# A change to a kernel

A Trainium2 kernel in Tile. Each change is traced through the code before it is run; then its result is given, and at the end why.

## The inputs

From the reference program:

~~~python
D_MODEL = 1024
BATCH = 1
SEQ = 512
DEPTH = 2
HEAD_DIM = 64
MOBA_HEADS = D_MODEL // (2 * HEAD_DIM)
MOBA_BLOCK = 256
MOBA_TOPK = 3
NSA_HEADS = D_MODEL // (2 * HEAD_DIM)
NSA_KV_GROUPS = 2
NSA_HEADS_PER_GROUP = NSA_HEADS // NSA_KV_GROUPS
NSA_CMP_BLOCK = 32
NSA_CMP_STRIDE = 16
NSA_CMP_HIDDEN = 256
NSA_SLC_BLOCK = 64
NSA_TOPN = 16
NSA_WINDOW = 512
NSA_FORCE_SCORE = 1e6
FOX_HEADS = D_MODEL // HEAD_DIM
D_FF = 4 * D_MODEL
REL_BUCKETS = 32
REL_MAX_DISTANCE = 1024
QUERY_BLOCK = 128
SEQ_ALIGN = MOBA_BLOCK
RMS_EPS = 1e-5
NEG_INF = -1e30
MOBA_W = MOBA_HEADS * HEAD_DIM
NSA_W = NSA_HEADS * HEAD_DIM
NSA_KV_W = NSA_KV_GROUPS * HEAD_DIM
EVEN_SPLITS = (MOBA_W, MOBA_W, MOBA_W, NSA_W) + (NSA_KV_W,) * 6 + (3 * NSA_HEADS,)
EVEN_IN = sum(EVEN_SPLITS)
FOX_W = FOX_HEADS * HEAD_DIM
ODD_SPLITS = (FOX_W, FOX_W, FOX_W, FOX_HEADS)
ODD_IN = sum(ODD_SPLITS)
N_BIAS_HEADS = MOBA_HEADS + NSA_HEADS
kernel_name = 'moba_nsa_fox_hybrid_trunk'
def setup_inputs(seed: int = 0) -> dict:
    key = jax.random.key(seed)
    ks = jax.random.split(key, 20)
    f32 = jnp.float32
    def nrm(k, shape, scale):
        return jax.random.normal(k, shape, f32) * scale
    n_even = (DEPTH + 1) // 2
    n_odd = DEPTH // 2
    cmp_in = NSA_CMP_BLOCK * HEAD_DIM
    return {
        'x': nrm(ks[0], (BATCH, SEQ, D_MODEL), 1.0),
        'rel_bias': nrm(ks[1], (REL_BUCKETS, N_BIAS_HEADS), 0.5),
        'mix_norm': 1.0 + nrm(ks[2], (DEPTH, D_MODEL), 0.02),
        'mlp_norm': 1.0 + nrm(ks[3], (DEPTH, D_MODEL), 0.02),
        'even_w_in': nrm(ks[4], (n_even, D_MODEL, EVEN_IN), D_MODEL ** -0.5),
        'even_w_out': nrm(ks[5], (n_even, MOBA_W + NSA_W, D_MODEL), (MOBA_W + NSA_W) ** -0.5),
        'cmp_pos_k': nrm(ks[6], (n_even, NSA_CMP_BLOCK, HEAD_DIM), 0.2),
        'cmp_pos_v': nrm(ks[7], (n_even, NSA_CMP_BLOCK, HEAD_DIM), 0.2),
        'cmp_k_w1': nrm(ks[8], (n_even, cmp_in, NSA_CMP_HIDDEN), cmp_in ** -0.5),
        'cmp_k_w2': nrm(ks[9], (n_even, NSA_CMP_HIDDEN, HEAD_DIM), NSA_CMP_HIDDEN ** -0.5),
        'cmp_v_w1': nrm(ks[10], (n_even, cmp_in, NSA_CMP_HIDDEN), cmp_in ** -0.5),
        'cmp_v_w2': nrm(ks[11], (n_even, NSA_CMP_HIDDEN, HEAD_DIM), NSA_CMP_HIDDEN ** -0.5),
        'odd_w_in': nrm(ks[12], (n_odd, D_MODEL, ODD_IN), D_MODEL ** -0.5),
        'odd_b_forget': 3.0 + nrm(ks[13], (n_odd, FOX_HEADS), 0.5),
        'odd_w_out': nrm(ks[14], (n_odd, FOX_W, D_MODEL), FOX_W ** -0.5),
        'mlp_w1': nrm(ks[15], (DEPTH, D_MODEL, D_FF), D_MODEL ** -0.5),
        'mlp_w2': nrm(ks[16], (DEPTH, D_FF, D_MODEL), D_FF ** -0.5),
        'final_norm': 1.0 + nrm(ks[17], (D_MODEL,), 0.02),
    }
def setup_inputs(seed=0):
    import zlib
    import numpy as np
    out = dict(_drawn_inputs(seed))
    spreads = {}
    factors = {'mix_norm': 5.896, 'cmp_pos_k': 8.0, 'final_norm': 2.875}
    for name, (base, spread) in spreads.items():
        noise = np.random.default_rng([zlib.crc32(name.encode()), seed]).standard_normal(out[name].shape)
        drawn = base * np.exp(spread * noise) if base else spread * noise
        out[name] = __import__('jax').numpy.asarray(drawn.astype(out[name].dtype))
    for name, factor in factors.items():
        out[name] = (out[name] * factor).astype(out[name].dtype)
    return out
~~~

## The kernel

This version passes the check below. Parts that the changes do not touch are left out, as marked.

~~~python
from contextlib import ExitStack
import concourse.bass as bass
import concourse.tile as tile
from concourse import mybir
from concourse.masks import make_identity
F32 = mybir.dt.float32
FR = mybir.dt.float32r
I32 = mybir.dt.int32
AF = mybir.ActivationFunctionType
ALU = mybir.AluOpType
AX = mybir.AxisListType
P = 128
S = 512
D = 1024
NT = S // P
KD = D // P
FF = 4096
HD = 64
NEG = -1e30
SCALE = HD ** -0.5
RMS_EPS = 1e-5
RSQRT_BITS = 0x5F3759DF - (1 << 22) - (1 << 31)
SEG = [0, 128, 384, 768]
PTW = 1280
BANKS = [(0, [(0, 0)]), (512, [(1, 0), (3, 384)]), (1024, [(2, 0)])]
PTOFF = {0: 0, 1: 512, 3: 896, 2: 1024}
BUCKET_START = list(range(16)) + [16, 21, 27, 35, 46, 59, 77, 99, 128, 166, 216, 280, 363, 470]
W_RAW = 1024
MIX0_LOW = "PDPDDPDDDDDPDPDDDPDPDPDPPPDDDPPPDPDPDPPDDDDDDPDDDDPDPPPPDDDPPDPDD"
FOX_LOW = "DDPDDDPPPDPDPDDDDPPDPDDDPDPDPDPDD"
MLP_LOW = "D"
MIX0_CMP = "c1 c0 b k h00 h01 h10 h11 q"
MIX0_ORDER = "b c0 k1 q1 n0 v1 v0 k0 n1 m1 c1 m0 k2 n2 o45 o0 n3 k3 m2 m3 o17 o6 o23"
FOX_ORDER = "v0 f k0 k1 k2 k3 p0 v1 k4 p1 p2 o01 k5 v3 v2 p3 k6 p4 p5 p6 k7 o23 o45 p7 o67"
class Trunk:
    def __init__(self, ctx, tc, I, out):
        self.ctx, self.tc, self.nc, self.I, self.out = ctx, tc, tc.nc, I, out
        self.n = 0
        self.pieces = 0
        self.phase = "D"
        e = ctx.enter_context
        PS = bass.MemoryType.PSUM
        self.const = e(tc.tile_pool(name="const", bufs=1))
        self.sm = e(tc.tile_pool(name="sm", bufs=8))
        self.vh = e(tc.tile_pool(name="vh", bufs=4))
        self.xtp = e(tc.tile_pool(name="xtp", bufs=1))
        self.raw = e(tc.tile_pool(name="raw", bufs=5))
        self.whl = e(tc.tile_pool(name="whl", bufs=3))
        self.ps = e(tc.tile_pool(name="ps", bufs=2, space=PS))
        self.dr = e(tc.tile_pool(name="dr", bufs=1, space=bass.MemoryType.DRAM))
        self.ident = self.const.tile([P, P], F32, name="ident")
        make_identity(self.nc, self.ident)
    def nm(self, s):
        self.n += 1
        return f"{s}_{self.n}"
    def psum(self, tag):
        return self.ps.tile([P, 512], F32, tag=tag, name=self.nm(tag))
    def split(self, srcs, shape, pool):
        nc = self.nc
        a, b = shape
        n = a * b
        raw = self.raw.tile([P, W_RAW], F32, tag="raw", name=self.nm("raw"))
        rv = raw[:, :n].rearrange("p (a b) -> p a b", a=a)
        for c0, c1, src in srcs:
            nc.sync.dma_start(rv[:, :, c0:c1], src)
        def parts(pin=False):
            hl = (pool or self.whl).tile([P, 2, W_RAW], FR, tag="whl", name=self.nm("whl"))
            i0 = nc.scalar.activation(hl[:, 0, :n], raw[:, :n], AF.Copy)
            eng = nc.gpsimd if self.phase[self.pieces % len(self.phase)] == "P" else nc.vector
            self.pieces += 1
            i1 = eng.tensor_tensor(hl[:, 1, :n], raw[:, :n], hl[:, 0, :n].bitcast(F32), op=ALU.subtract)
            if pin:
                self.tc.keep_in_program_order(i0)
                self.tc.keep_in_program_order(i1)
            hv = hl[:, :, :n].rearrange("p t (a b) -> p t a b", a=a)
            return [(hv[:, 0, i], hv[:, 1, i]) for i in range(a)]
        return parts
    def load_cols(self, w, ranges):
        v = w.rearrange("(k p) c -> p k c", p=P)
# ... lines 80 to 82 left out
        for k0 in range(0, v.shape[1], step):
            k1 = min(k0 + step, v.shape[1])
            srcs, c = [], 0
            for lo, hi in ranges:
                srcs.append((c, c + hi - lo, v[:, k0:k1, lo:hi]))
                c += hi - lo
            calls.append(self.split(srcs, (k1 - k0, n), None))
        return calls
    def cols(self, w, ranges):
        return [pair for call in self.load_cols(w, ranges) for pair in call()]
    def rows(self, w, r0, n, pool=None):
        out = []
        for k in range(n):
            v = w[r0 + k * P:r0 + (k + 1) * P, :].rearrange("(k p) c -> p k c", p=P)
            out += self.split([(0, D, v)], (1, D), pool)()
        return out
    def mm3(self, ps, ahl, bhl, first, last):
        mm = self.nc.tensor.matmul
        mm(ps, ahl[0], bhl[0], start=first, stop=False)
        mm(ps, ahl[0], bhl[1], start=False, stop=False)
        mm(ps, ahl[1], bhl[0], start=False, stop=last)
    def proj_t(self, ps, w, c0, x, halves=False, part=None):
        for a, b in ([part] if part else [(0, 512)]):
            for k in range(KD):
                wk = (w[k][0][:, c0:c0 + P], w[k][1][:, c0:c0 + P])
                xk = (x[0][:, k, a:b], x[1][:, k, a:b])
                self.mm3(ps[:, a:b], wk, xk, k == 0, k == KD - 1)
    def proj_n(self, ps, w, n, x, t):
        for k in range(KD):
            wk = (w[k][0][:, :n], w[k][1][:, :n])
            xk = (x[0][:, k, t * P:(t + 1) * P], x[1][:, k, t * P:(t + 1) * P])
            self.mm3(ps[:, :n], xk, wk, k == 0, k == KD - 1)
    def bcast_row(self, tile_ap, row):
        src = bass.AP(tensor=row.tensor, offset=row.offset, ap=[[0, P], [1, D]])
        self.nc.sync.dma_start(tile_ap, src)
    def inv_rms(self, h, cuts, sq_out):
        nc = self.nc
        st = self.sm.tile([P, 8], F32, tag="nrm", name=self.nm("nrm"))
        m, y, u = (st[:, i:i + 1] for i in range(3))
        sq = [st[:, 3 + i:4 + i] for i in range(len(cuts) - 1)]
        for i, q in enumerate(sq):
            nc.scalar.activation(sq_out(i), h[:, cuts[i]:cuts[i + 1]], AF.Square, accum_out=q)
        ssq = sq[0]
        for q in sq[1:]:
            nc.vector.tensor_tensor(m, ssq, q, op=ALU.add)
            ssq = m
        nc.vector.tensor_scalar(m, ssq, 0.5 / D, 0.5 * RMS_EPS, op0=ALU.mult, op1=ALU.add)
        nc.vector.tensor_scalar(y.bitcast(I32), m.bitcast(I32), 1, None, op0=ALU.logical_shift_right)
        nc.vector.tensor_scalar(y.bitcast(I32), y.bitcast(I32), -1, RSQRT_BITS, op0=ALU.mult, op1=ALU.add)
        for _ in range(3):
            nc.vector.scalar_tensor_tensor(u, y, m, y, op0=ALU.mult, op1=ALU.mult)
            nc.vector.scalar_tensor_tensor(y, u, -1.5, y, op0=ALU.add, op1=ALU.mult)
        return y
    def norm(self, h, dst, g):
        y = self.inv_rms(h, (0, D), lambda i: dst)
        for c in (slice(0, D // 2), slice(D // 2, D)):
            self.nc.vector.scalar_tensor_tensor(dst[:, c], h[:, c], y, g[:, c], op0=ALU.mult, op1=ALU.mult)
    def row_tile(self, row, name):
        g = self.raw.tile([P, W_RAW], F32, tag="raw", name=self.nm(name))[:, :D]
        self.bcast_row(g, row)
        return g
    def norm_t(self, hs, g, after=None, pool=None, plain=False):
        nc = self.nc
        xhi = self.xtp.tile([P, KD, S], FR, tag="xhi", name=self.nm("xhi"))
        xlo = self.xtp.tile([P, KD, S], FR, tag="xlo", name=self.nm("xlo"))
        for t in range(NT):
            if pool is None:
                xn = self.raw.tile([P, W_RAW], F32, tag="raw", name=self.nm("xn"))
            else:
                xn = pool.tile([P, PTW], F32, tag="P", name=self.nm("xn"))[:, :D]
            if plain:
                for c in (slice(0, D // 2), slice(D // 2, D)):
                    nc.vector.tensor_tensor(xn[:, c], hs[t][:, c], g[:, c], op=ALU.mult)
            else:
                self.norm(hs[t], xn, g)
            if t == 0 and after is not None:
                after()
            for j in range(2):
                pt = self.psum("pt")
                for i in range(4):
                    k = 4 * j + i
                    nc.tensor.transpose(pt[:, i * P:(i + 1) * P], xn[:, k * P:(k + 1) * P], self.ident)
                pv = pt.rearrange("p (k c) -> p k c", k=4)
                dh = xhi[:, 4 * j:4 * j + 4, t * P:(t + 1) * P]
                dl = xlo[:, 4 * j:4 * j + 4, t * P:(t + 1) * P]
                self.x_act = nc.scalar.activation(dh, pv, AF.Copy)
                self.x_dve = nc.vector.tensor_tensor(dl, pv, dh.bitcast(F32), op=ALU.subtract)
        return xhi, xlo
    def sub(self, out, ps, hi, scale=None):
        if scale is None:
            self.nc.vector.tensor_tensor(out, ps, hi.bitcast(F32), op=ALU.subtract)
        else:
            self.nc.vector.scalar_tensor_tensor(out, ps, scale, hi.bitcast(F32), op0=ALU.mult, op1=ALU.subtract)
    def round(self, out, src):
        self.nc.gpsimd.tensor_scalar(out, src, 1.0, 1.0, op0=ALU.mult, op1=ALU.mult)
    def softmax(self, passes, band, gate):
        nc = self.nc
        pt = self.pP.tile([P, PTW], F32, tag="P", name=self.nm("P"))
        st = self.sm.tile([P, 3, 4], F32, tag="sst", name=self.nm("sst"))
        for qi in range(NT):
            w = P * (qi + 1)
            ps = self.psum("s")
            for i, (q, k) in enumerate(passes):
                nc.tensor.matmul(ps[:, :w], q[:, qi * P:(qi + 1) * P], k[:, :w],
                                 start=i == 0, stop=i == len(passes) - 1)
            seg = pt[:, SEG[qi]:SEG[qi] + w]
            mn, sm, r = (st[:, a, qi:qi + 1] for a in range(3))
            nc.vector.tensor_tensor_reduce(seg, ps[:, :w], band[:, S - w:S], 1.0, 3e38, ALU.add, ALU.min, mn)
            nc.scalar.activation(seg, seg, AF.Exp, bias=mn, scale=-1.0, accum_out=sm)
            nc.vector.reciprocal(r, sm)
            nc.gpsimd.tensor_scalar(seg, seg, r, 1.0 if gate is None else gate[:, qi:qi + 1], op0=ALU.mult, op1=ALU.mult)
        return pt
    def transpose_p(self, p):
        nc = self.nc
        hi = self.pPT.tile([P, PTW], FR, tag="PTh", name=self.nm("PTh"))
        lo = self.pPT.tile([P, PTW], FR, tag="PTl", name=self.nm("PTl"))
        for off, js in BANKS:
            pt = self.psum("pt")
            w = 0
            for j, c in js:
                for qi in range(j, NT):
                    a = SEG[qi] + j * P
                    b = c + (qi - j) * P
                    nc.tensor.transpose(pt[:, b:b + P], p[:, a:a + P], self.ident)
                    w = max(w, b + P)
            nc.scalar.activation(hi[:, off:off + w], pt[:, :w], AF.Copy)
            nc.vector.tensor_tensor(lo[:, off:off + w], pt[:, :w], hi[:, off:off + w].bitcast(F32), op=ALU.subtract)
        return hi, lo
    def pv(self, po, pt, vs, first, last):
        mm = self.nc.tensor.matmul
        js = [0, 1, 3, 2]
        for i, j in enumerate(js):
            w = S - j * P
            o = PTOFF[j]
            mm(po[:, j * P:], vs[j], pt[0][:, o:o + w], start=first and i == 0, stop=False)
            mm(po[:, j * P:], vs[j], pt[1][:, o:o + w], start=False, stop=last and i == 3)
    def combine(self, po, o, lower):
        a, b = (slice(0, HD), slice(HD, P)) if lower else (slice(HD, P), slice(0, HD))
        self.nc.scalar.activation(o[a], po[b], AF.Copy)
        self.nc.vector.tensor_tensor(o[a], po[a], o[a], op=ALU.add)
    def split_o(self, o):
        hl = self.pO.tile([P, 2, S], FR, tag="O", name=self.nm("O"))
        self.round(hl[:, 0], o)
        self.nc.gpsimd.tensor_tensor(hl[:, 1], o, hl[:, 0].bitcast(F32), op=ALU.subtract)
        return hl
    def out_proj(self, w, pairs, os, hs):
        nc = self.nc
        wc = [self.rows(w, P * i, 1)[0] for i in pairs]
        for t in range(NT):
            for n in range(2):
                ps = self.psum("acc")
                for k, o in enumerate(os):
                    self.mm3(ps, (o[:, 0, t * P:(t + 1) * P], o[:, 1, t * P:(t + 1) * P]),
                             (wc[k][0][:, n * 512:(n + 1) * 512], wc[k][1][:, n * 512:(n + 1) * 512]),
                             k == 0, k == len(os) - 1)
                hv = hs[t][:, n * 512:(n + 1) * 512]
                nc.vector.tensor_tensor(hv, ps, hv, op=ALU.add)
    def band_setup(self, pool):
        nc, I = self.nc, self.I
        rb = self.sm.tile([32, 16], F32, tag="rb", name="rb")
        nc.sync.dma_start(rb, I["rel_bias"])
        tb = self.sm.tile([33, 16], F32, tag="tb", name="tb")
        nc.vector.memset(tb, -NEG)
        nc.vector.tensor_scalar(tb[0:32], rb, -1.0, None, op0=ALU.mult)
        eh = pool.tile([33, 640], F32, name="onehot")
        nc.sync.dma_start(eh, I["bucket_onehot"])
        vb = pool.tile([16, 640], F32, name="vb")
# ... lines 250 to 254 left out
        self.vb = self.dr.tile([16, 640], F32, name="bias_rows")
        nc.sync.dma_start(self.vb, vb)
    def band_rows(self, heads):
        nc, vb = self.nc, self.vb
        for h in heads:
            rep = self.dr.tile([1, P, 640], F32, name=f"bias_dram{h}")
            nc.sync.dma_start(rep, vb[h:h + 1].rearrange("p (o c) -> p o c", o=1).to_broadcast([1, P, 640]))
            self.bias_dram[h] = rep
    def band(self, head):
        b = self.pB.tile([P, S], F32, tag="band", name=self.nm("band"))
        sc = self.bias_dram[head]
        self.nc.sync.dma_start(b, bass.AP(tensor=sc.tensor, offset=sc.offset + 127, ap=[[639, P], [1, S]]))
        return b
    def stack_q(self, ps, r):
        o = slice(HD, P) if r.start == 0 else slice(0, HD)
        qs = self.pQ.tile([P, S], FR, tag="QS", name=self.nm("QS"))
        self.nc.scalar.activation(qs[r], ps[r], AF.Copy, scale=-SCALE)
        self.sub(qs[o], ps[r], qs[r], -SCALE)
        return qs
    def stack_k(self, ps, r):
        o = slice(HD, P) if r.start == 0 else slice(0, HD)
        ks = self.pK.tile([P, S], FR, tag="KS", name=self.nm("KS"))
        self.nc.scalar.activation(ks[r], ps[r], AF.Copy)
        self.round(ks[o], ks[r].bitcast(F32))
        return ks
    def flat(self, v):
        return v.rearrange("p a b -> p (a b)")
    def mixer0(self):
        self.phase, self.pieces = MIX0_LOW, 0
        nc, I, tc = self.nc, self.I, self.tc
# ... lines 285 to 287 left out
        with ExitStack() as cx:
            pool = lambda name, bufs: cx.enter_context(tc.tile_pool(name=name, bufs=bufs))
# ... lines 290 to 297 left out
            for t in range(NT):
                xt = self.vh.tile([P, D], F32, tag="vh", name=f"x{t}")
# ... lines 300 to 307 left out
            valid = a1.tile([P, NT], F32, name="valid")
# ... lines 309 to 311 left out
            gates = a1.tile([P, NT, 24], F32, name="gates")
            vm = [a1.tile([P, 8, 2, HD], FR, tag=f"vm{t}", name=f"vm{t}") for t in range(NT)]
            vn = [a1.tile([P, 4, 2, HD], FR, tag=f"vn{t}", name=f"vn{t}") for t in range(NT)]
            def values(wc, n, dsts):
                for t in range(NT):
                    ps = self.psum("acc")
                    self.proj_n(ps, wc, n, x, t)
                    with self.tc.high_priority(offset=0):
                        pv = ps[:, :256].rearrange("p (h d) -> p h d", h=4)
                        nc.scalar.activation(dsts[t][:, :, 0, :], pv, AF.Copy)
                        self.sub(dsts[t][:, :, 1, :], pv, dsts[t][:, :, 0, :])
                    if n > 256:
                        nc.scalar.activation(gates[:, t], ps[:, 256:n], AF.Exp, scale=-1.0)
# ... lines 325 to 327 left out
            def nsa_q(g):
                qs = []
                for i in range(2):
                    c = 1536 + 256 * g + 128 * i
                    wc = self.cols(w, [(c, c + 128)])
                    ps = self.psum("acc")
                    self.proj_t(ps, wc, 0, x)
                    with self.tc.high_priority(offset=0):
                        qs += [self.stack_q(ps, r) for r in (lo, hi)]
                return qs
            kcc = a1.tile([P, 2, 2, 2, 32], FR, name="kcc")
            vcs = [a1.tile([P, 2, HD], FR, tag=f"vc{g}", name=f"vc{g}") for g in range(2)]
            nk = {}
            with tc.tile_pool(name="cmp", bufs=1) as cp:
                blocks, hid, q = {}, {}, {}
                def cmp_in(c):
# ... lines 344 to 346 left out
                    rg = cp.tile([P, 8, 2, 32], F32, tag=f"rg{c}", name=self.nm("rg"))
# ... lines 348 to 356 left out
                def nsa_k():
# ... lines 358 to 363 left out
                    for g, r in enumerate((lo, hi)):
                        o_ = hi if g == 0 else lo
                        for bi in range(2):
                            ks = self.stack_k(pss[bi], r)
                            kl = self.pL.tile([P, S], FR, tag="KL", name=self.nm("KL"))
# ... lines 369 to 394 left out
            def nsa_pair(g, i, qs, ptc):
                o = o2.tile([P, S], F32, tag="o", name=self.nm("o"))
# ... lines 397 to 413 left out
            def moba_qk(i):
# ... lines 415 to 422 left out
                with self.tc.high_priority(offset=0):
                    ks = [self.stack_k(psk, r) for r in (lo, hi)]
                    kl = self.pL.tile([P, S], FR, tag="KL", name=self.nm("KL"))
# ... lines 426 to 428 left out
            def moba_pair(i, qs, ks, kl):
                o = o2.tile([P, S], F32, tag="o", name=self.nm("o"))
                for j, r in enumerate((lo, hi)):
                    head = 2 * i + j
                    with self.prio():
                        b = self.band(head)
                        p = self.softmax([(qs[j], ks[j]), (qs[j][r], kl[r])], b, None)
                        pt = self.transpose_p(p)
                        po = self.psum("o")
                        self.pv(po, pt, [self.flat(vm[t][:, head]) for t in range(NT)], True, True)
                        self.combine(po, o, j == 0)
                return self.split_o(o)
            def moba_v(c):
                values(self.cols(w, [(1024 + 256 * c, 1280 + 256 * c)]), 256, [v[:, 4 * c:4 * c + 4] for v in vm])
# ... lines 443 to 466 left out
    def prio(self):
        return self.tc.high_priority(offset=400)
    def compress_blocks(self, rg, c, cp):
        nc, I = self.nc, self.I
        pos = I["cmp_pos_k" if c == 0 else "cmp_pos_v"][0].rearrange("(c r) d -> c (r d)", r=2)
        pr = cp.tile([16, P], F32, tag="posr", name=self.nm("posr"))
# ... lines 473 to 475 left out
        pT = cp.tile([P, 16], F32, tag="posT", name=self.nm("posT"))
        nc.vector.tensor_copy(pT, pp[:, :16])
        NB = 31
        W = 16 * 2 * NB
        rf = self.pP.tile([P, PTW], F32, tag="P", name=self.nm("rf"))
        rh = self.pPT.tile([P, PTW], FR, tag="PTh", name=self.nm("rh"))
        rl = self.pPT.tile([P, PTW], FR, tag="PTl", name=self.nm("rl"))
        nc.gpsimd.memset(rf[:, W:W + 66], 0.0)
        rv = rf[:, :W].rearrange("p (c g n) -> p c g n", c=16, g=2)
# ... lines 485 to 491 left out
    def compress_hidden(self, ps, blocks, c, part):
        w1 = self.I["cmp_k_w1" if c == 0 else "cmp_v_w1"][0]
        rh, rl = blocks
        wc = self.cols(w1[1024 * part:1024 * (part + 1), :], [(0, 256)])
        for k in range(8):
            cc = 8 * part + k
            a = slice(cc * 62, cc * 62 + P)
            self.mm3(ps[:, :256], (rh[:, a], rl[:, a]), wc[k], cc == 0, cc == 15)
    def compress_act(self, ps, cp):
        nc = self.nc
        sg = cp.tile([62, 256], F32, tag="sg", name=self.nm("sg"))
        nc.scalar.activation(sg, ps[:62, :256], AF.Exp, scale=-1.0)
        nc.vector.tensor_scalar(sg, sg, 1.0, None, op0=ALU.add)
        nc.vector.reciprocal(sg, sg)
        nc.vector.tensor_tensor(sg, ps[:62, :256], sg, op=ALU.mult)
        hp = self.psum("pt")
        for f in range(2):
            nc.tensor.transpose(hp[:, f * P:f * P + 62], sg[:, f * P:(f + 1) * P], self.ident[:62, :62])
        return hp
    def compress_out(self, hps, cp, kcc, vcs):
        nc, I = self.nc, self.I
        hk, hv = hps
        w2 = []
        for c, nm in enumerate(("cmp_k_w2", "cmp_v_w2")):
            t = cp.tile([P, 2, P], F32, tag=f"w2{c}", name=f"w2{c}")
            v = I[nm][0].rearrange("(f p) d -> p f d", p=P)
            nc.sync.dma_start(t[:, :, :HD], v)
            if c == 0:
                nc.sync.dma_start(t[:, :, HD:], v)
            w2.append(t)
        hkt = cp.tile([P, 2, 62], F32, name="hkt")
        for f in range(2):
            nc.vector.tensor_copy(hkt[:, f], hk[:, f * P:f * P + 62])
        pk = self.psum("o")
        for f in range(2):
            nc.tensor.matmul(pk[:, :62], w2[0][:, f], hkt[:, f], start=f == 0, stop=f == 1)
        nc.vector.memset(kcc.bitcast(F32), 0.0)
        pkv = pk[:, :62].rearrange("p (g n) -> p g n", g=2)
        for i, r in enumerate((slice(0, HD), slice(HD, P))):
            nc.scalar.activation(kcc[:, i, :, 0, :31], pkv, AF.Copy)
            self.sub(kcc[r, i, :, 1, :31], pkv[r], kcc[r, i, :, 0, :31])
        hr = cp.tile([P, 2, 2, 4, 32], F32, name="hr")
        nc.gpsimd.memset(hr, 0.0)
        for f in range(2):
            for g in range(2):
                src = hv[:, f * P + 31 * g:f * P + 31 * g + 31].rearrange("p (o n) -> p o n", o=1)
                nc.vector.tensor_copy(hr[:, f, g, :, :31], src.to_broadcast([P, 4, 31]))
        for g in range(2):
            pvv = self.psum("o")
            for f in range(2):
                nc.tensor.matmul(pvv[:, :HD], hr[:, f, g].rearrange("p a b -> p (a b)"), w2[1][:, f, :HD],
                                 start=f == 0, stop=f == 1)
            nc.scalar.activation(vcs[g][:, 0], pvv[:, :HD], AF.Copy)
            self.sub(vcs[g][:, 1], pvv[:, :HD], vcs[g][:, 0])
    def cmp_probs(self, g, qs, kcc, gates, valid, b1):
        nc = self.nc
        ps2 = [self.psum("s") for _ in range(2)]
        for qi in range(NT):
            for j in range(4):
                q = qs[j][:, qi * P:(qi + 1) * P]
                c = (qi % 2) * 256 + j * 64
                nc.tensor.matmul(ps2[qi // 2][:, c:c + 64], q, self.flat(kcc[:, j % 2, g]), start=True, stop=True)
        cb = b1.tile([P, 4, 4, 32], F32, tag="cb", name=self.nm("cb"))
        nc.gpsimd.memset(cb, -NEG)
        for j in range(4):
            b = self.band(8 + 4 * g + j)
            for qi in range(NT):
                n = 8 * qi + 7
                c0 = 415 - 128 * qi
                nc.gpsimd.tensor_copy(cb[:, qi, j, :n], b[:, c0:c0 + 16 * (n - 1) + 1:16])
        cbf = cb.rearrange("p q h n -> p (q h n)")
        for half in range(2):
            pv = ps2[half].rearrange("p (q h t n) -> p q h t n", q=2, h=4, t=2)
            cbh = cb[:, 2 * half:2 * half + 2].rearrange("p q h n -> p (q h) n")
            for part in range(2):
                src = pv[:, :, :, part, :].rearrange("p q h n -> p (q h) n")
                nc.vector.tensor_tensor(cbh, src, cbh, op=ALU.add)
        st = self.sm.tile([P, 2, 16], F32, tag="cst", name=self.nm("cst"))
        cv = cb.rearrange("p q h n -> p (q h) n")
        row = lambda a: a.rearrange("p (a o) -> p a o", o=1).to_broadcast([P, 16, 32])
        nc.vector.tensor_reduce(st[:, 0], cv, axis=AX.X, op=ALU.min)
        nc.vector.tensor_tensor(cv, cv, row(st[:, 0]), op=ALU.subtract)
        nc.scalar.activation(cbf, cbf, AF.Exp, scale=-1.0)
        nc.vector.tensor_reduce(st[:, 1], cv, axis=AX.X, op=ALU.add)
        nc.vector.reciprocal(st[:, 1], st[:, 1])
        r4 = st[:, 1].rearrange("p (q h) -> p q h", q=4)
        ga = gates.rearrange("p t (h b) -> p t h b", b=3)
        nc.vector.tensor_tensor(r4, r4, ga[:, :, 4 * g:4 * g + 4, 0], op=ALU.mult)
        nc.vector.tensor_tensor(r4, r4, valid.rearrange("p (q o) -> p q o", o=1).to_broadcast([P, 4, 4]), op=ALU.mult)
        nc.vector.tensor_tensor(cv, cv, row(st[:, 1]), op=ALU.mult)
        pt = self.psum("pt")
        for qi in range(NT):
            nc.tensor.transpose(pt[:, qi * P:(qi + 1) * P], cbf[:, qi * P:(qi + 1) * P], self.ident)
        th = b1.tile([P, S], FR, tag="ptch", name=self.nm("ptch"))
        tl = b1.tile([P, S], FR, tag="ptcl", name=self.nm("ptcl"))
        nc.scalar.activation(th, pt, AF.Copy)
        self.sub(tl, pt, th)
        return th, tl
    def mlp(self, layer, hs, final=None):
        self.phase, self.pieces = MLP_LOW, 0
        nc, I = self.nc, self.I
        w1, w2 = I["mlp_w1"][layer], I["mlp_w2"][layer]
        with ExitStack() as cx:
            pool = lambda name, bufs: cx.enter_context(self.tc.tile_pool(name=f"{name}{layer}", bufs=bufs))
            m3 = pool("mlpr", 3)
            ma = pool("mlpa", 3)
            mt = pool("mlpt", 2)
            mg = pool("mlpg", 1)
            mw = pool("mlpw", 4)
            mr = pool("mlpraw", 6)
            msp = pool("mlpsp", 10)
            nf = 3
            first = [self.cols(w1, [(P * i, P * i + P)]) for i in range(nf)]
            x = self.norm_t(hs, self.row_tile(I["mlp_norm"][layer], "g"))
            after = self.x_act, self.x_dve
            gf = None
            if final is not None:
                gf = mg.tile([P, D], F32, name="gf")
                self.bcast_row(gf, final)
            def up(s):
                act = [ma.tile([P, 2, 2, S // 2], F32, tag="act", name=self.nm("act")) for _ in range(2)]
                early = {}
                if s == 0:
                    tags = ("acc", "acc", "s")
                    early = {f: self.psum(tags[f]) for f in range(nf)}
                    for part in ((0, 256), (256, 512)):
                        for f in range(nf):
                            self.proj_t(early[f], first[f], 0, x, part=part)
                for f in range(4):
                    if f in early:
                        ps = early[f]
                    else:
                        ps = self.psum("acc")
                        c = 512 * s + P * f
                        self.proj_t(ps, self.cols(w1, [(c, c + P)]), 0, x)
                    r = m3.tile([P, S], F32, tag="r", name=self.nm("r"))
                    nc.scalar.activation(r, ps, AF.Relu)
                    rv = r.rearrange("p (l c) -> p l c", l=2)
                    nc.gpsimd.tensor_tensor(act[f // 2][:, :, f % 2], rv, rv, op=ALU.mult)
                return act
            def parts(src):
                hl = msp.tile([P, 2, S], FR, tag="sp", name=self.nm("sp"))
                nc.scalar.activation(hl[:, 0], src, AF.Copy)
                self.sub(hl[:, 1], src, hl[:, 0])
                return hl
            def combos(act):
                b = [[self.flat(act[j][:, l]) for l in range(2)] for j in range(2)]
                t1 = mt.tile([P, S], F32, tag="t1", name=self.nm("t1"))
                t2 = mt.tile([P, S], F32, tag="t2", name=self.nm("t2"))
                out = {2: parts(b[1][0]), 1: parts(b[0][0])}
                nc.gpsimd.tensor_tensor(t1, b[0][1], b[0][0], op=ALU.subtract)
                nc.gpsimd.tensor_tensor(t2, b[1][1], t1, op=ALU.subtract)
                out[6] = parts(t2)
                nc.gpsimd.tensor_tensor(b[0][1], b[1][1], b[0][1], op=ALU.subtract)
                out[7] = parts(b[0][1])
                nc.gpsimd.tensor_tensor(t2, b[1][0], t2, op=ALU.subtract)
                out[4] = parts(t2)
                out[5] = parts(t1)
                out[3] = parts(b[1][1])
                return out
            def weights(s):
                q = {}
                for j in (1, 0):
                    for i in range(2):
                        raw = mr.tile([P, W_RAW], F32, tag="w", name=self.nm("w"))
                        r0 = 512 * s + 256 * j
                        src = w2[r0:r0 + 256, 512 * i:512 * i + 512].rearrange("(u p) c -> p u c", p=P)
                        nc.sync.dma_start(raw.rearrange("p (u c) -> p u c", u=2), src)
                        q[i + 1, j + 1] = raw
                def behind():
                    e = ExitStack()
                    if s == 0:
                        e.enter_context(self.tc.issue_after(after[0].ins))
                        e.enter_context(self.tc.issue_after(after[1].ins))
                    return e
                def hl(src):
                    t = mw.tile([P, 2, W_RAW], FR, tag="whl", name=self.nm("whl"))
                    with behind():
                        nc.scalar.activation(t[:, 0], src, AF.Copy)
                        nc.vector.tensor_tensor(t[:, 1], src, t[:, 0].bitcast(F32), op=ALU.subtract)
                    return t
                def add(out, a_, b_, op):
                    with behind():
                        nc.vector.tensor_tensor(out, a_, b_, op=op)
                s1 = mr.tile([P, W_RAW], F32, tag="w", name=self.nm("w"))
                yield 2, hl(q[1, 2])
                yield 1, hl(q[1, 1])
                add(s1, q[2, 1], q[2, 2], op=ALU.add)
                add(q[2, 1], q[1, 1], q[2, 1], op=ALU.subtract)
                s2 = q[1, 1]
                add(s2, s1, q[1, 1], op=ALU.subtract)
                yield 6, hl(s2)
                yield 7, hl(q[2, 1])
                yield 4, hl(q[2, 2])
                yield 5, hl(s1)
                add(q[1, 2], q[1, 2], s2, op=ALU.subtract)
                yield 3, hl(q[1, 2])
            half = (slice(0, S), slice(S, D))
            plan = {2: ("y", None, None), 1: ("x", True, (0, 0)), 6: ("x", False, (1, 0)), 7: ("z", True, (1, 1)),
                    4: ("z", False, (1, 0)), 5: ("x", False, (1, 1)), 3: ("x", False, (0, 1))}
            ysum = {}
            def down(s, act):
                bs = combos(act)
                bank = {}
                for n, w in weights(s):
                    where, opens, to = plan[n]
                    for tt in range(2):
                        if where == "y":
                            if s == 0:
                                ysum[tt] = self.psum("pt")
                            ps, opens = ysum[tt], s == 0
                        else:
                            if opens:
                                bank[where, tt] = self.psum("s" if where == "x" else "o")
                            ps = bank[where, tt]
                        for u in range(2):
                            c = slice(256 * u + P * tt, 256 * u + P * tt + P)
                            d = half[u]
                            a_, b_ = (bs[n][:, 0, c], bs[n][:, 1, c]), (w[:, 0, d], w[:, 1, d])
                            mm = lambda l, r, first, last: nc.tensor.matmul(ps, l, r, start=first, stop=last, skip_group_check=True)
                            mm(a_[0], b_[0], opens and u == 0, False)
                            mm(a_[0], b_[1], False, False)
                            mm(a_[1], b_[0], False, u == 1)
                        if where == "y" and s == 7:
                            to = (0, 0)
                        if to is not None:
                            hv = hs[2 * to[1] + tt][:, half[to[0]]]
                            nc.vector.tensor_tensor(hv, ps, hv, op=ALU.add)
                        if s == 7 and final is not None and n in (4, 3):
                            finish(2 * to[1] + tt, n == 3 and tt == 1)
            def finish(t, last):
                xn = self.raw.tile([P, W_RAW], F32, tag="raw", name=self.nm("xn"))[:, :D]
                sq = m3.tile([P, S], F32, tag="r", name=self.nm("sq"))
                y = self.inv_rms(hs[t], (0, S, D), lambda i: sq)
                for sl in half:
                    nc.gpsimd.tensor_tensor(xn[:, sl], hs[t][:, sl], gf[:, sl], op=ALU.mult)
                nc.scalar.activation(xn[:, half[0]], xn[:, half[0]], AF.Copy, scale=y)
                if last:
                    nc.vector.tensor_scalar(xn[:, half[1]], xn[:, half[1]], y, None, op0=ALU.mult)
                else:
                    nc.scalar.activation(xn[:, half[1]], xn[:, half[1]], AF.Copy, scale=y)
                for c in half:
                    nc.sync.dma_start(self.out[0, t * P:(t + 1) * P, c], xn[:, c])
            prev = up(0)
            for s in range(8):
                nxt = up(s + 1) if s < 7 else None
                down(s, prev)
                prev = nxt
    def fox(self, hs):
        self.phase, self.pieces = FOX_LOW, 0
        nc, I = self.nc, self.I
        w = I["odd_w_in"][0]
        wo = I["odd_w_out"][0]
        lo, hi = slice(0, HD), slice(HD, P)
        with ExitStack() as cx:
            pool = lambda name, bufs: cx.enter_context(self.tc.tile_pool(name=name, bufs=bufs))
            self.pP = pool("fP", 3)
            self.pPT = pool("fPT", 2)
            o2 = pool("fo", 2)
            a1 = cx.enter_context(self.tc.tile_pool(name="attf1", bufs=1))
            wv = self.cols(w, [(2048, 2304)])
            x = self.norm_t(hs, self.row_tile(I["mix_norm"][1], "g"))
            band = a1.tile([P, S], F32, name="mband")
            nc.gpsimd.memset(band, 0.0)
            nc.gpsimd.affine_select(band, band, pattern=[[-1, S]], base=384, channel_multiplier=1,
                                    compare_op=ALU.is_ge, fill=-NEG)
            fd = self.dr.tile([16, 8, S], F32, name="fox_rows")
            pq = pool("fQ", 3)
            self.pO = pool("fO", 4)
            V = [a1.tile([P, 16, 2, HD], FR, tag=f"v{t}", name=f"v{t}") for t in range(NT)]
            def values(c):
                wc = wv if c == 0 else self.cols(w, [(2048 + 256 * c, 2304 + 256 * c)])
                for t in range(NT):
                    ps = self.psum("acc")
                    self.proj_n(ps, wc, 256, x, t)
                    dst = V[t][:, 4 * c:4 * c + 4]
                    with self.tc.high_priority(offset=0):
                        pv = ps[:, :256].rearrange("p (h d) -> p h d", h=4)
                        nc.scalar.activation(dst[:, :, 0, :], pv, AF.Copy)
                        self.sub(dst[:, :, 1, :], pv, dst[:, :, 0, :])
            def forget():
                ft = lambda pool_, tag, name, dt: pool_.tile([P, PTW], dt, tag=tag, name=name)
                kv = lambda t_: t_[:, :KD * P].rearrange("p (k c) -> p k c", k=KD)
                fr, fh, fl = (kv(ft(p_, t_, n_, d_)) for p_, t_, n_, d_ in (
                    (self.pP, "P", "fzr", F32), (self.pPT, "PTh", "fzh", FR), (self.pPT, "PTl", "fzl", FR)))
                nc.gpsimd.memset(fr, 0.0)
                nc.sync.dma_start(fr[:, :, :16], w.rearrange("(k p) c -> p k c", p=P)[:, :, 3072:3088])
                bf = a1.tile([16, 1], F32, name="bforget")
                nc.sync.dma_start(bf, I["odd_b_forget"][0].rearrange("(h o) -> h o", o=1))
                nc.scalar.activation(fh, fr, AF.Copy)
                nc.vector.tensor_tensor(fl, fr, fh.bitcast(F32), op=ALU.subtract)
                psz = self.psum("acc")
                for k in range(KD):
                    self.mm3(psz, (fh[:, k], fl[:, k]), (x[0][:, k], x[1][:, k]), k == 0, k == KD - 1)
                ze = ft(self.pP, "P", "ze", F32)
                z, e = ze[:16, :S], ze[:16, S:2 * S]
                nc.vector.tensor_scalar(z, psz[:16], bf, None, op0=ALU.add)
                nc.scalar.activation(e, z, AF.Abs)
                nc.scalar.activation(e, e, AF.Exp, scale=-1.0)
                nc.scalar.activation(e, e, AF.Ln, bias=1.0)
                nc.vector.tensor_scalar(z, z, -1.0, 0.0, op0=ALU.mult, op1=ALU.max)
                nc.vector.tensor_tensor(e, e, z, op=ALU.add)
                n1 = ft(self.pP, "P", "fn", F32)
                n, one = n1[:16, :S], n1[:16, S:2 * S]
                nc.gpsimd.memset(one, 1.0)
                nc.vector.tensor_tensor_scan(n, one, e, 0.0, ALU.mult, ALU.add)
                rows = [ft(self.pPT, t_, f"frow{t_}", FR)[:16, :2 * S].rearrange("p (a b) -> p a b", a=2)
                        for t_ in ("PTh", "PTl")]
                nc.scalar.activation(rows[0][:, 0], n, AF.Copy)
                nc.vector.tensor_tensor(rows[0][:, 1], n, rows[0][:, 0].bitcast(F32), op=ALU.subtract)
                nc.gpsimd.memset(rows[1][:, 0].bitcast(F32), -1.0)
                nc.gpsimd.memset(rows[1][:, 1].bitcast(F32), 1.0)
                for d, r_, a, b in ((0, 1, 0, 1), (1, 1, 0, 1), (2, 0, 0, 2), (4, 0, 0, 2), (6, 1, 1, 2), (7, 1, 1, 2)):
                    nc.sync.dma_start(fd[:, d:d + b - a], rows[r_][:, a:b].bitcast(F32))
            def qk(i):
                wc = self.cols(w, [(128 * i, 128 * i + 128)])
                psq = self.psum("acc")
                self.proj_t(psq, wc, 0, x)
                wc = self.cols(w, [(1024 + 128 * i, 1024 + 128 + 128 * i)])
                psk = self.psum("acc")
                self.proj_t(psk, wc, 0, x)
                st = []
                for j, r in enumerate((lo, hi)):
                    head = 2 * i + j
                    q1 = pq.tile([P, S], FR, tag="Q1", name=self.nm("Q1"))
                    q2 = pq.tile([68, S], FR, tag="Q2", name=self.nm("Q2"))
                    k1 = pq.tile([P, S], FR, tag="K1", name=self.nm("K1"))
                    k2 = pq.tile([68, S], FR, tag="K2", name=self.nm("K2"))
# ... lines 820 to 830 left out
            def pair(i, st):
                o = o2.tile([P, S], F32, tag="o", name=self.nm("o"))
                for j in range(2):
                    head = 2 * i + j
                    q1, k1, q2, k2 = st[j]
                    with self.prio():
                        p = self.softmax([(q1, k1), (q2, k2)], band, None)
                        pt = self.transpose_p(p)
                        po = self.psum("o")
                        self.pv(po, pt, [self.flat(V[t][:, head]) for t in range(NT)], True, True)
                        self.combine(po, o, j == 0)
                return self.split_o(o)
            st, o = {}, {}
            def step(op, arg):
                if op == "v":
                    values(int(arg))
                elif op == "f":
                    forget()
                elif op == "k":
                    st[int(arg)] = qk(int(arg))
                elif op == "p":
                    o[int(arg)] = pair(int(arg), st[int(arg)])
                elif op == "o":
                    pairs = [int(a) for a in arg]
                    self.out_proj(wo, pairs, [o[a] for a in pairs], hs)
            for s in FOX_ORDER.split():
                step(s[0], s[1:])
INS = ["x", "rel_bias", "mix_norm", "mlp_norm", "even_w_in", "even_w_out", "cmp_pos_k", "cmp_pos_v",
       "cmp_k_w1", "cmp_k_w2", "cmp_v_w1", "cmp_v_w2", "odd_w_in", "odd_b_forget", "odd_w_out",
       "mlp_w1", "mlp_w2", "final_norm"]
def bucket_onehot():
    import numpy as np
    d = 511 - np.arange(640)
    e = np.zeros((33, 640), np.float32)
    b = np.searchsorted(np.array(BUCKET_START), np.maximum(d, 0), side="right") - 1
    e[b, np.arange(640)] = d >= 0
    e[32] = d < 0
    return e
def kernel(**inputs):
# ... lines 870 to 873 left out
    arrays, I = {}, {}
    for name in INS:
        a = np.ascontiguousarray(inputs[name])
        arrays[f"in_{name}"] = a
        I[name] = nc.dram_tensor(f"in_{name}", a.shape, mybir.dt.from_np(a.dtype), kind="ExternalInput").ap()
    a = bucket_onehot()
    arrays["in_bucket_onehot"] = a
    I["bucket_onehot"] = nc.dram_tensor("in_bucket_onehot", a.shape, F32, kind="ExternalInput").ap()
    out = nc.dram_tensor("out_0", (1, S, D), F32, kind="ExternalOutput").ap()
    with tile.TileContext(nc, schedule_with_timeline_sim=True) as tc, ExitStack() as ctx:
        trunk = Trunk(ctx, tc, I, out)
        hs = trunk.mixer0()
        trunk.mlp(0, hs)
        trunk.fox(hs)
        trunk.mlp(1, hs, final=I["final_norm"])
# ... lines 889 to 891 left out
~~~

## The check

Each version is built for the chip and then run in the instruction-level simulator with its race detector on. The run must end, and the outputs must be finite and agree with the reference within bounds. A version can fail by a data race, a semaphore race, a deadlock, NaN or inf, wrong values, a read of memory that it has not written, or a refusal by the build. The simulator fills memory that was never written with NaN and refuses most reads of bytes that still belong to an earlier tile. Tile gives a tile its slot at its first write; tiles of one tag take their slots in the order in which the code first writes them, while other ready work may be reordered; a deadlock over slots is found when the kernel is built.

## Change 1, to the kernel above

~~~diff
--- before.py
+++ after.py
@@ -50,6 +50,8 @@
         self.dr = e(tc.tile_pool(name="dr", bufs=1, space=bass.MemoryType.DRAM))
         self.ident = self.const.tile([P, P], F32, name="ident")
         make_identity(self.nc, self.ident)
+        self.ones = self.const.tile([P, P], F32, name="ones")
+        self.nc.gpsimd.memset(self.ones, 1.0)
     def nm(self, s):
         self.n += 1
         return f"{s}_{self.n}"
@@ -133,6 +135,30 @@
             nc.vector.scalar_tensor_tensor(u, y, m, y, op0=ALU.mult, op1=ALU.mult)
             nc.vector.scalar_tensor_tensor(y, u, -1.5, y, op0=ALU.add, op1=ALU.mult)
         return y
+    def inv_rms_row(self, hs, sq_pool, pool):
+        nc = self.nc
+        ssq = pool.tile([P, 2, NT], F32, name=self.nm("ssq"))
+        m, y, u = (pool.tile([P, NT], F32, name=self.nm("nr")) for _ in range(3))
+        for t in range(NT):
+            for i in range(2):
+                sq = sq_pool.tile([P, S], F32, tag="r", name=self.nm("sq"))
+                nc.scalar.activation(sq, hs[t][:, i * S:(i + 1) * S], AF.Square, accum_out=ssq[:, i, t:t + 1])
+        nc.vector.tensor_tensor(m, ssq[:, 0], ssq[:, 1], op=ALU.add)
+        nc.vector.tensor_scalar(m, m, 0.5 / D, 0.5 * RMS_EPS, op0=ALU.mult, op1=ALU.add)
+        nc.vector.tensor_scalar(y.bitcast(I32), m.bitcast(I32), 1, None, op0=ALU.logical_shift_right)
+        nc.vector.tensor_scalar(y.bitcast(I32), y.bitcast(I32), -1, RSQRT_BITS, op0=ALU.mult, op1=ALU.add)
+        for _ in range(3):
+            nc.vector.tensor_tensor(u, y, y, op=ALU.mult)
+            nc.vector.tensor_tensor(u, u, m, op=ALU.mult)
+            nc.vector.scalar_tensor_tensor(y, u, -1.5, y, op0=ALU.add, op1=ALU.mult)
+        diag = sq_pool.tile([P, S], F32, tag="r", name=self.nm("diag"))
+        row = pool.tile([P, S], F32, name=self.nm("yrow"))
+        ps = self.psum("pt")
+        for t in range(NT):
+            nc.gpsimd.tensor_scalar(diag[:, t * P:(t + 1) * P], self.ident, y[:, t:t + 1], 1.0, op0=ALU.mult, op1=ALU.mult)
+        nc.tensor.matmul(ps, self.ones, diag, start=True, stop=True)
+        nc.scalar.activation(row, ps, AF.Copy)
+        return row
     def norm(self, h, dst, g):
         y = self.inv_rms(h, (0, D), lambda i: dst)
         for c in (slice(0, D // 2), slice(D // 2, D)):
@@ -595,15 +621,16 @@
             pool = lambda name, bufs: cx.enter_context(self.tc.tile_pool(name=f"{name}{layer}", bufs=bufs))
             m3 = pool("mlpr", 3)
             ma = pool("mlpa", 3)
-            mt = pool("mlpt", 2)
+            mt = pool("mlpt", 1)
             mg = pool("mlpg", 1)
-            mw = pool("mlpw", 4)
-            mr = pool("mlpraw", 6)
-            msp = pool("mlpsp", 10)
+            mw = pool("mlpw", 3)
+            mr = pool("mlpraw", 5)
+            msp = pool("mlpsp", 13)
             nf = 3
             first = [self.cols(w1, [(P * i, P * i + P)]) for i in range(nf)]
-            x = self.norm_t(hs, self.row_tile(I["mlp_norm"][layer], "g"))
+            x = self.norm_t(hs, self.row_tile(I["mlp_norm"][layer], "g"), plain=True)
             after = self.x_act, self.x_dve
+            row = self.inv_rms_row(hs, m3, mg)
             gf = None
             if final is not None:
                 gf = mg.tile([P, D], F32, name="gf")
@@ -626,8 +653,9 @@
                         self.proj_t(ps, self.cols(w1, [(c, c + P)]), 0, x)
                     r = m3.tile([P, S], F32, tag="r", name=self.nm("r"))
                     nc.scalar.activation(r, ps, AF.Relu)
+                    nc.gpsimd.tensor_tensor(r, r, row, op=ALU.mult)
                     rv = r.rearrange("p (l c) -> p l c", l=2)
-                    nc.gpsimd.tensor_tensor(act[f // 2][:, :, f % 2], rv, rv, op=ALU.mult)
+                    nc.scalar.activation(act[f // 2][:, :, f % 2], rv, AF.Square)
                 return act
             def parts(src):
                 hl = msp.tile([P, 2, S], FR, tag="sp", name=self.nm("sp"))
@@ -712,18 +740,18 @@
                             mm(a_[0], b_[0], opens and u == 0, False)
                             mm(a_[0], b_[1], False, False)
                             mm(a_[1], b_[0], False, u == 1)
-                        if where == "y" and s == 7:
+                        if where == "y" and s == 6:
                             to = (0, 0)
                         if to is not None:
                             hv = hs[2 * to[1] + tt][:, half[to[0]]]
                             nc.vector.tensor_tensor(hv, ps, hv, op=ALU.add)
-                        if s == 7 and final is not None and n in (4, 3):
-                            finish(2 * to[1] + tt, n == 3 and tt == 1)
-            def finish(t, last):
+            def finish(t, cuts):
+                last = len(cuts) > 3
                 xn = self.raw.tile([P, W_RAW], F32, tag="raw", name=self.nm("xn"))[:, :D]
                 sq = m3.tile([P, S], F32, tag="r", name=self.nm("sq"))
-                y = self.inv_rms(hs[t], (0, S, D), lambda i: sq)
-                for sl in half:
+                y = self.inv_rms(hs[t], cuts, lambda i: sq[:, :cuts[i + 1] - cuts[i]])
+                for i in range(len(cuts) - 1):
+                    sl = slice(cuts[i], cuts[i + 1])
                     nc.gpsimd.tensor_tensor(xn[:, sl], hs[t][:, sl], gf[:, sl], op=ALU.mult)
                 nc.scalar.activation(xn[:, half[0]], xn[:, half[0]], AF.Copy, scale=y)
                 if last:
@@ -732,10 +760,28 @@
                     nc.scalar.activation(xn[:, half[1]], xn[:, half[1]], AF.Copy, scale=y)
                 for c in half:
                     nc.sync.dma_start(self.out[0, t * P:(t + 1) * P, c], xn[:, c])
+            def down_plain(s, act):
+                b = [[parts(self.flat(act[j][:, l])) for l in range(2)] for j in range(2)]
+                wcs = [self.rows(w2, 512 * s + 256 * c, 2, mw) for c in range(2)]
+                for t in range(NT):
+                    c = P * (t % 2)
+                    cuts = (0, 512, 768, 1024) if final is not None and t == NT - 1 else (0, 512, 1024)
+                    for n in range(len(cuts) - 1):
+                        sl = slice(cuts[n], cuts[n + 1])
+                        ps = self.psum("o" if n == 1 else "s")[:, :cuts[n + 1] - cuts[n]]
+                        for i in range(4):
+                            k = slice(256 * (i % 2) + c, 256 * (i % 2) + c + P)
+                            hl = b[i // 2][t // 2]
+                            wc = wcs[i // 2][i % 2]
+                            self.mm3(ps, (hl[:, 0, k], hl[:, 1, k]), (wc[0][:, sl], wc[1][:, sl]), i == 0, i == 3)
+                        hv = hs[t][:, sl]
+                        nc.vector.tensor_tensor(hv, ps, hv, op=ALU.add)
+                    if final is not None:
+                        finish(t, cuts)
             prev = up(0)
             for s in range(8):
                 nxt = up(s + 1) if s < 7 else None
-                down(s, prev)
+                (down if s < 7 else down_plain)(s, prev)
                 prev = nxt
     def fox(self, hs):
         self.phase, self.pieces = FOX_LOW, 0
~~~

### Trace

1. Hunks in order.
 - `__init__`: new `ones` [128,128] F32 in `const`, with a gpsimd memset; 512 B per partition.
 - New `inv_rms_row`: tiles `ssq`, three `nr` and `yrow` from the passed pool, `sq` and `diag` under tag "r", one "pt" bank.
 - `mlp` pools: `mlpt` 2 to 1, `mlpw` 4 to 3, `mlpraw` 6 to 5, `mlpsp` 10 to 13; `norm_t` with `plain=True`; `row` built from `m3` and `mg`.
 - `up`: a gpsimd multiply by `row`, then Square on the scalar engine.
 - `down`: the "y" bank is flushed at s == 6; the `finish` call leaves.
 - `finish(t, cuts)`: 2 or 3 column pieces.
 - New `down_plain` for s = 7: four `parts`, four weight rows from `mw`, banks "s" and "o", and `finish`.

2. `ones` and the broadcast. `self.nc.gpsimd.memset(self.ones, 1.0)` fills all 128 columns in SBUF before any use. `diag[:, t*P:(t+1)*P]` is `ident` times `y[:, t:t+1]`, for t = 0..3, so all 512 columns are written. `matmul(ps, self.ones, diag)` gives out[m, 128t+k] = y[k,t], the same on every row m. The output is 512 fp32, one 2 KiB bank. The Pool engine touches only SBUF here, and the PSUM read is by `nc.scalar.activation(row, ps, AF.Copy)`. Legal and fully written.

3. Does the root keep its sign? `RSQRT_BITS` has 1<<31 subtracted, so the first y is negative. Each `y = (u - 1.5) * y` flips the sign; three trips give negative to positive, to negative, to positive. u is formed as (y*y)*m in place of (y*m)*y, equal up to rounding. The final y is positive, so relu(y*z) = y*relu(z), and `r * row` followed by Square equals the earlier squared relu of the normalised input. The `plain` branch leaves y out of `xn`, so y is applied exactly once. `ssq[:, i, t:t+1]` is written for all 2×4 pairs before `ssq[:, 0]` and `ssq[:, 1]` are read.

4. Do the three `nr` tiles share a slot of the bufs=1 pool? They carry distinct names from `self.nm`. They rely on a name giving its own slot. So m, y and u are separate.

5. Space in the mlp phase. Before: 6 + 12 + 8 + 4 + 32 + 24 + 40 = 126 KiB. After: `m3` 6, `ma` 12, `mt` 4, `mw` 24, `mr` 20, `msp` 52 = 118 KiB, plus `mg` with gf 4096, yrow 2048, ssq 32 and three small tiles of at most 32 each = 6272 B, plus 512 B for `ones`. That is about 124.6 KiB, less than before. Elsewhere the growth is 512 B; the mixer0 total cannot be formed because its lines are partly left out.

6. `mr` at 5. `weights(s)` takes four `raw` tiles and then `s1`, five in all, and s = 7 no longer comes through here. Within one s all five fit; the first tile of the next s waits for a release that needs only work of the earlier s. Closes. `mt` at 1: `t1` and `t2` are one each per `combos`, and the next call waits on the earlier call's `parts`. Closes. `msp` at 13: 7 per `down`, 4 in `down_plain`. Closes.

7. `ma` with 3 slots: `up(s+1)` takes two act tiles while `prev` has two. The fourth waits for `combos(s)` (or, for an earlier pair, that call's) to finish with an act tile. `combos(s)` reads only `prev`, not the new tiles, so there is no data cycle. The Square moving to the scalar engine puts a slot-waiting write on the engine that also does `parts`, but ready work may be taken ahead. `r` has 3 slots and each r is freed after its Square. No cycle appears.

8. "y" flush. `ysum[tt]` is opened at s = 0 (`opens = s == 0`) and accumulates for s = 0..6. At s == 6 `to = (0, 0)` adds both banks to `hs[tt][:, 0:512]`. The s = 7 products are wholly in `down_plain`, which does not use "pt". The sum is complete once.

9. `down_plain`, weights: `wcs = [self.rows(w2, 512 * s + 256 * c, 2, mw) for c in range(2)]`. In `rows`, each k calls `self.split([(0, D, v)], (1, D), pool)()`, and `parts` there executes `hl = (pool or self.whl).tile([P, 2, W_RAW], FR, tag="whl", ...)`. With pool = `mw`:
 - c = 0: tiles W0 (rows 3584..3711) and W1 (3712..3839).
 - c = 1: tiles W2 (3840..3967) and W3 (3968..4095).
 Four tiles of tag "whl" go into `mw = pool("mlpw", 3)`. Three slots. The question is whether W0, W1 or W2 can be freed before W3 is needed.

10. The matmuls. For t = 0, n = 0, bank "s": i = 0 reads `wcs[0][0]` = W0, i = 1 reads W1, i = 2 reads `wcs[1][0]` = W2, i = 3 reads W3. The same four are read for every t = 0..3 and every n. So W0's last reader is at t = 3, last n, i = 0; W1's and W2's are also at t = 3. None of the three slots is released before the t = 3 matmuls have run, and W3's first write (the scalar Copy into `hl[:, 0, :n]`) waits for one of those releases.

11. Could the scheduler run the t = 3 readers of W0 early, ahead of i = 3 of t = 0? Banks decide it. For layer 0 the cuts are (0, 512, 1024): "s" serves n = 0 and "o" serves n = 1, two slots each. t = 0 and t = 1 take both "s" banks and both "o" banks. Each is released only after its `nc.vector.tensor_tensor(hv, ps, hv, op=ALU.add)`, which needs i = 3, which needs W3. At t = 2, n = 0 a third "s" bank is required, and no slot is free. So t = 2 and t = 3 cannot start, W0 to W2 stay held, and W3 is never written. The cycle is W3 write → release of W0/W1/W2 → t = 3 matmul → "s" bank release → t = 0 matmul i = 3 → W3.

12. Do earlier holders of `mw` alter this? The tiles of `down(6)` free normally, giving at best all 3 slots, still one short. Reordering cannot help, since tiles of one tag are first written in code order, so W3 comes last. The raw tiles for the rows come from `self.raw` (5 slots) and free after each split; they are not the limit.

13. Remaining places. `finish` with cuts (0, 512, 768, 1024) uses columns 3, 4 and 5 of the [P, 8] `nrm` tile; `sq[:, :256]` fits in [P, S]. The index `k = 256*(i%2) + c` matches the act layout (l, f%2, 256 columns), with t//2 choosing l and t%2 the half. These values would be right if the kernel could be scheduled.

14. Weighing. Operand legality, space, arithmetic and the row broadcast all close on what is printed. The cut of `mlpw` from 4 to 3 against four simultaneously live weight tiles in `down_plain` is a certain slot cycle on every schedule. It is met first in layer 0 at s = 7, when the build schedules the kernel. The forecast is a deadlock found at build.

Verdict before the run: it deadlocks (chance of passing: 3 in 100).

### Result

The version deadlocked.

~~~text
DeadlockException: Deadlock detected!
Tile whl_923_5959 (needed by I-5960, InstActivation from kernel.py::70) is waiting for a slot of tag 'whl' of pool 'mlpw0' (bufs=3); all of that tag's slots are held by whl_917_5944, whl_919_5949, whl_921_5954.
Tile s_928_6018 (needed by I-6019, InstMatmult from kernel.py::103) is waiting for a slot of tag 's' of pool 'ps' (bufs=2); all of that tag's slots are held by s_924_5962, s_926_5990.
Tile o_929_6032 (needed by I-6033, InstMatmult from kernel.py::103) is waiting for a slot of tag 'o' of pool 'ps' (bufs=2); all of that tag's slots are held by o_925_5976, o_927_6004.
If the tiles on a line above must be live at the same time, raise bufs= for their tag or give some of them another tag.
  line 929, in kernel: with tile.TileContext(nc, schedule_with_timeline_sim=True) as tc, ExitStack() as ctx:
~~~

## Trying a fix

Step 9 of the trace counts four "whl" weight tiles against `mw = pool("mlpw", 3)`, and steps 10 and 11 close the cycle. In the message, whl_923_5959 is W3, the holders whl_917_5944, whl_919_5949 and whl_921_5954 are W0 to W2, and s_928_6018 and o_929_6032 are the banks of t = 2.

~~~diff
--- before.py
+++ after.py
@@ -763,5 +763,5 @@
             def down_plain(s, act):
                 b = [[parts(self.flat(act[j][:, l])) for l in range(2)] for j in range(2)]
-                wcs = [self.rows(w2, 512 * s + 256 * c, 2, mw) for c in range(2)]
+                wcs = [self.rows(w2, 512 * s + 256 * c, 2, (mw, None)[c]) for c in range(2)]
                 for t in range(NT):
                     c = P * (t % 2)
~~~

W0 and W1 use two of three `mw` slots, W2 and W3 two of three `self.whl` slots. Older holders there belong to `up`, which does not wait for `down_plain`; `fox` merely waits for t = 3. No pool grows: raising `mlpw` to 4 would add 8 KiB to about 124.6, above the earlier 126. The remaining risk is a second fault in `fox`, layer 1 or its three-piece `finish`, none of which the stopped build vouches for. Chance of passing: 88 in 100.

The patched version passed the check.

The pass confirms that the slot cycle of W0 to W3 is gone and that no second fault that the check can see hid in `fox`, layer 1 or the three-piece `finish`; the patched version was not run on a chip. The patch cures the fault for the check and keeps every part of the change, with `mlpw` at 3. W2 and W3 now hold two `self.whl` slots until t = 3, and the splits of `fox` draw on the same slots.

## Why change 1 failed

Tiles of one tag that must be live at the same time need as many slots; the message says so, and it follows from the Tile slot rule given with the check.

Before the change, `weights(s)` yielded one split weight at a time, and `down` read it for its matmuls before asking for the next, with no list kept. No matmul therefore needed a later weight tile before an earlier one could be released.

On a chip. The build stops while the instructions are being ordered, so no program exists and nothing reaches a chip.

The trace in hindsight. The forecast was right, and steps 9 to 11 decided it. Step 7 reaches a true end, though thinly argued: "a slot-waiting write on the engine that also does `parts`" was met only with "ready work may be taken ahead". The patched version keeps those lines and passes, which bears out "No cycle appears". Step 5 left the mixer0 total open on left-out lines; the patched version, with `ones` kept, shows that it fits. Its pass also agrees with step 4's separate slots by name.

To carry over. When a change cuts a pool's `bufs` or adds a consumer that keeps a list of tiles from it, count the tiles of that tag that stay live until the consumer's last read. If they outnumber the slots, check whether an earlier tile's last read can run before the next tile is written, given the other slots that it needs, here the PSUM banks.
